# A change to a kernel

A Trainium2 kernel in raw Bass. Each change is traced through the code before it is run; then its result is given, and at the end why.

## The inputs

From the reference program:

~~~python
D_MODEL = 1024
BATCH = 1
SEQ = 512
DEPTH = 1
CTX_LEN = 256
GRID_W = 64
N_MIXERS = 2
EPS = 1e-6
N_MOD = 6
HG_EXPAND = 128
HG_HEADS = D_MODEL // HG_EXPAND
HG_DV = D_MODEL // HG_HEADS
HG_CHUNK = 64
N_HG_PROJ = 5
POOL_WINDOWS = (2, 4, 8, 16)
POOL_GROUPS = len(POOL_WINDOWS)
POOL_GDIM = D_MODEL // POOL_GROUPS
N_EXPERTS = 16
N_EXPERT_GROUPS = 4
EXPERTS_PER_GROUP = N_EXPERTS // N_EXPERT_GROUPS
TOP_K = 2
D_EXPERT = 256
DEPTH_2 = 2
CHUNK = 64
N_CONV_LAYERS = (DEPTH_2 + 1) // 2
N_GDN_LAYERS = DEPTH_2 // 2
CONV_WIDTH = 3
GDN_HEADS = 8
GDN_HEAD_DIM = D_MODEL // GDN_HEADS
GDN_QK_DIM = GDN_HEADS * GDN_HEAD_DIM
GDN_V_DIM = GDN_HEADS * GDN_HEAD_DIM
GDN_CONV_WIDTH = 4
GDN_IN_DIM = 2 * GDN_QK_DIM + 2 * GDN_V_DIM + 2 * GDN_HEADS
N_GROUPS = 8
EXPERTS_PER_GROUP_2 = 8
N_EXPERTS_2 = N_GROUPS * EXPERTS_PER_GROUP_2
D_EXPERT_2 = D_MODEL // 4
D_SHARED = D_MODEL // 2
MOE_BLOCK = 128
NORM_EPS = 1e-6
_drawn_inputs = setup_inputs
def setup_inputs(seed=0):
    out = dict(first_inputs(seed))
    for name, value in second_inputs(seed + 1).items():
        if name != "x":
            out[name + "_2"] = value
    return out
def setup_inputs(seed=0):
    import zlib
    import numpy as np
    out = dict(_drawn_inputs(seed))
    spreads = {}
    factors = {'ctx': 27.267,
     'c_ctx': 6.793,
     'hg_lb_bwd': 2.975,
     'gdn_norm_w_2': 14.11,
     'moe_group_b_2': 5.052,
     'moe_expert_b_2': 5.57,
     'hg_lb_fwd': 4.157}
    for name, (base, spread) in spreads.items():
        noise = np.random.default_rng([zlib.crc32(name.encode()), seed]).standard_normal(out[name].shape)
        drawn = base * np.exp(spread * noise) if base else spread * noise
        out[name] = __import__('jax').numpy.asarray(drawn.astype(out[name].dtype))
    for name, factor in factors.items():
        out[name] = (out[name] * factor).astype(out[name].dtype)
    return out
~~~

## The kernel

This version passes the check below. Parts that the changes do not touch are left out, as marked.

~~~python
F = 1024
NTOK = 512
NCTX = 256
EPS = 1e-6
class Dry:
    def __getattr__(self, name):
        return lambda *a, **k: self
    def __enter__(self):
        return self
    def __exit__(self, *a):
        return False
    def __gt__(self, other):
        return self
class Line:
    def __init__(self, name, sem, marks):
        self.name, self.sem, self.marks = name, sem, marks
    def begin(self, e):
        self.e, self.n, self.passed = e, 0, {}
    def mark(self, *label):
        self.n += 1
        if label:
            self.marks[label] = (self.sem, self.n)
        return self.sem, 1
    def here(self):
        return (self.sem, self.n)
    def end(self, name):
        self.marks["end", name, self.name] = self.here()
    def wait_ge(self, *marks):
        for m in marks:
            if m is not None and m[1] > self.passed.get(m[0], 0):
                self.e.wait_ge(m[0], m[1])
                self.passed[m[0]] = m[1]
    def skip(self, before):
        if before:
            self.e.wait_ge(self.sem, before)
        if self.n > before:
            self.e.sem_inc(self.sem, self.n - before)
class Arrive:
    def __init__(self, sem, marks):
        self.sem, self.marks, self.n = sem, marks, 0
    def next(self, *label):
        self.n += 1
        if label:
            self.marks[label] = (self.sem, 16 * self.n)
        return self.sem, 16
    def skip(self, e, before):
        if before:
            e.wait_ge(self.sem, 16 * before)
        if self.n > before:
            e.sem_inc(self.sem, 16 * (self.n - before))
class Turn:
    def __init__(self, which, held):
        self.which, self.held, self.n = list(which), held, 0
    def take(self, done):
        i = self.which[self.n % len(self.which)]
        self.n += 1
        before, self.held[i] = self.held.get(i), done
        return i, before
def program(nc, I, out):
# ... lines 60 to 73 left out
    def sem(name):
        return ctx.enter_context(nc.semaphore(name))
# ... lines 76 to 78 left out
    for at_, n in ((2048, 2 * 2048), (6 * 2048 + 1024, 1024), (AR0 + 30976, 1024), (2 * 2048, 2 * 2048), (4 * 2048, 4 * 2048), *((AR0 + o, 4096) for o in (6144, 8192, 12288, 16384, 18432, 20480, 27136)),
                   *((AR0 + o, 6144) for o in (0, 17408, 23552))):
        with nc.sbuf_tensor(f"before{at_}", [128, at_], f32):
# ... lines 82 to 92 left out
    iota = sb("iota", [128, 128])
    thr = sb("thr", [128, 24])
    epsc = sb("epsc", [128, 2])
    tok1 = sb("tok1", [128, 4])
    tile128 = sb("tile128", [128, 4])
    wrt = sb("wrt", [128, 584])
    cols = sb("cols", [128, 512])
    sc = sb("sc", [128, 24])
    mod1 = sb("mod1", [128, 96])
    mod2 = sb("mod2", [128, 96])
    nrm = sb("nrm", [128, 64])
    small = sb("small", [128, 256])
    lbc = sb("lbc", [128, 80])
    vec = sb("vec", [128, 432])
    PS = ctx.enter_context(nc.psum_tensor("PS", [128, 8, 512], f32))
    def view(off, *shape):
        n = 1
        for s in shape:
            n *= s
        v = ar[:, off:off + n]
        if len(shape) == 1:
            return v
        names = "abcd"[:len(shape)]
        return v.rearrange(f"p ({' '.join(names)}) -> p {' '.join(names)}", **dict(zip(names, shape)))
    def part(off):
        return second[AR0 + off][:, :].rearrange("p (k n) -> p k n", k=8)
    def bc(a, *shape):
        return a.to_broadcast([a.shape[0], *shape])
    marks, bank_of, slot_of, pair_of = {}, {}, {}, {}
    state = {}
# ... lines 123 to 129 stand in the diff
    d_comb = [sem(f"d_comb{i}") for i in range(8)]
    d_over = [[sem(f"d_over{j}_{i}") for i in range(n)] for j, n in enumerate((7, 8, 8))]
    def at(*label):
        m = marks.get(label)
        if m is None and not state["dry"]:
            raise KeyError(label)
        return m
    def fresh(dry):
        state.clear()
        state["dry"] = dry
        state["slots"], state["banks"], state["pairs"] = {}, {}, {}
        state["ring"] = {i: Arrive(s, marks) for i, s in enumerate(d_ring + d_more)}
        state["d"] = {n: Arrive(s, marks) for n, s in d_sem.items()}
        state["comb"] = [Arrive(s, marks) for s in d_comb]
        state["over"] = [[Arrive(s, marks) for s in row] for row in d_over]
    def D(name):
        return state["d"][name]
    def banks(*which):
        return Turn(which, state["banks"])
    def slots(*which):
        return Turn(which, state["slots"])
    def meet(line, name):
        line.wait_ge(*(at("end", name, o) for o in ("pe", "ve", "ac", "gp") if o != line.name), line.here())
    def bank(*label):
        return PS[:, bank_of.get(label, 0), :]
    def take(turn, *label, done=None):
        bank_of[label], before = turn.take(done or ("ev", *label))
        if before:
            P.wait_ge(at(*before))
        return PS[:, bank_of[label], :]
# ... lines 160 to 174 left out
        V.e.tensor_tensor(o, a, b, op).then_inc(*V.mark(*label))
    def ts(o, a, s1, s2, op0, op1, *label):
        V.wait_ge(V.here())
        if s2 is None:
            V.e.tensor_scalar(o, a, s1, None, op0).then_inc(*V.mark(*label))
        else:
            V.e.tensor_scalar(o, a, s1, s2, op0, op1).then_inc(*V.mark(*label))
    def stt(o, a, s, b, op0, op1, *label):
        V.wait_ge(V.here())
        V.e.scalar_tensor_tensor(o, a, s, b, op0, op1).then_inc(*V.mark(*label))
    def red(o, a, op, *label):
        V.wait_ge(V.here())
        V.e.tensor_reduce(o, a, AX, op).then_inc(*V.mark(*label))
    def cp(o, a, *label):
        V.wait_ge(V.here())
        V.e.tensor_copy(o, a).then_inc(*V.mark(*label))
    def recip(o, a, *label):
        V.wait_ge(V.here())
        V.e.reciprocal(o, a).then_inc(*V.mark(*label))
    def gtt(o, a, b, op, *label):
        G.wait_ge(G.here())
        G.e.tensor_tensor(o, a, b, op).then_inc(*G.mark(*label))
    def gcp(o, a, *label):
        G.wait_ge(G.here())
        G.e.tensor_copy(o, a).then_inc(*G.mark(*label))
    def fill(o, v, *label):
        G.wait_ge(G.here())
        G.e.memset(o, v).then_inc(*G.mark(*label))
    def sel(o, i, pattern, base, cm, *label, op=ALU.is_ge, fillv=0.0):
# ... lines 204 to 210 stand in the diff
        return a.rearrange("p (k n) -> p k n", k=k)
    def load(turn, src, k, done, *label):
        slot_of[label], before = turn.take(done)
        if before:
            S.wait_ge(at(*before))
        S.e.dma_start(unit(*label, k=k), src).then_inc(*state["ring"][slot_of[label]].next("ld", *label))
    def cols_of(w, c0):
        return w[:, c0:c0 + 256].rearrange("(k p) n -> p k n", p=128)
    def load2(turn, src, *label):
        load(turn, src, 8, ("lo", *label), *label)
    def pair(*label):
        i = pair_of.get(label, 0)
        return [second[4 * 2048][:, (2 * i + j) * 2048:(2 * i + j + 1) * 2048].rearrange("p (k n) -> p k n", k=8) for j in range(2)]
    def high(done, *label):
        pair_of[label], before = state["pairs"]["turn"].take(done)
        A.wait_ge(at("ld", *label), at(*before) if before else None)
        act(pair(*label)[0], unit(*label), ACT.Copy, "hi", *label)
    def low(*label):
        hi, lo = pair(*label)
        V.wait_ge(at("ld", *label), at("hi", *label))
        tt(lo, unit(*label), hi.bitcast(f32), ALU.subtract, "lo", *label)
    def rsqrt(s, n, *label):
        act(s, s, ACT.Ln, scale=1.0 / n, bias=epsc[:, 0:1])
        act(s, s, ACT.Exp, *label, scale=-0.5)
    crep = [view(15104 + 256 * i, 8, 32) for i in range(2)]
    stage = view(16384, 4, 128)
    xl = view(20480, 4, F)
    xc = view(24576, 2, F)
    rows = lambda v: v.rearrange("(r p) -> r p", p=128)
# ... lines 240 to 306 left out
        G.e.iota(ioti, pattern=[[1, 128]], base=0, channel_multiplier=0).then_inc(*G.mark())
# ... lines 308 to 317 left out
    MODS = [(I["w_mod"][0], 0, 2, colA[:, BM:BM + 48], m1)]
    MODS += [(I["ada_w_2"][i], 1, 1, colB[:, 48 * i:48 * i + 48], m2[i].unsqueeze(2)) for i in range(2)]
    def mod_sp(n, turn):
        c, r = 1024 * (n % 24 // 4), 256 * (n % 4)
        load(turn, MODS[n // 24][0][r:r + 256, c:c + 1024].rearrange("(k p) n -> p k n", p=128), 2, ("ps", "mod", n), "mod", n)
# ... lines 323 to 342 left out
    def mod_ve(g):
        _, _, nv, bias, dest = MODS[g // 6]
# ... lines 345 to 351 left out
    def first_sp():
# ... lines 353 to 357 left out
        turn = slots(*range(8))
# ... lines 359 to 363 left out
        turn = state["all"] = banks(0, 1, 2, 4, 5, 6, 7)
# ... lines 365 to 425 left out
    def value_sp():
        turn = slots(0, 1)
        turn.n = 1
# ... lines 429 to 436 left out
        turn = state["all"]
# ... lines 438 to 532 left out
    MODS_OF = [[] for _ in range(16)]
# ... lines 534 to 544 left out
    def hgrn_sp():
# ... lines 546 to 549 left out
        turn = slots(0, 4)
        state["slots"][4] = ("ps", "modt", 2)
# ... lines 552 to 554 left out
        for it in range(16):
            if it == 15:
                state["slots"].update({s_: ("ps", "z", 15) for s_ in (1, 2, 3)})
                load2(slots(1), cols_of(w_in, 4 * F), "g", 0)
# ... lines 559 to 593 left out
        turn = state["body"]
# ... lines 595 to 632 left out
    def hgrn_pe():
        state["q"], state["zl"], state["z"], state["body"] = banks(0), banks(1), banks(2), banks(*range(4, 8))
        for _ in proj_pe(0):
            pass
        for _ in proj_pe(1):
# ... lines 638 to 720 left out
    def hgrn_ac():
        splits_ac(0)
        splits_ac(1)
        for _ in elem_ac(0):
# ... lines 725 to 801 left out
    def states_ve(it):
# ... lines 803 to 806 left out
        before = None
        for s0 in (0, 4):
# ... lines 809 to 811 left out
            for x_, t in enumerate(some):
# ... lines 813 to 818 left out
                else:
                    stt(dst, before, dec[i][:, t:t + 1], kv, ALU.mult, ALU.add, *label)
                before = dst
# ... lines 822 to 830 left out
    def hgrn_ve():
        splits_ve(0)
        splits_ve(1)
        for _ in elem_ve(0):
# ... lines 835 to 871 left out
    def hgrn_gp():
# ... lines 873 to 875 left out
        for it in range(16):
            for _ in elem_gp(it):
                pass
    def transposed2_pe(src, name, turn, *before):
        P.wait_ge(*before)
# ... lines 881 to 904 left out
    def row_gp(col, diag, name, *before):
        G.wait_ge(*before)
# ... lines 907 to 938 left out
    def gate_sp():
        turn = slots(0, 1)
# ... lines 941 to 945 left out
        turn = slots(2, 3, 0)
        for s_ in (2, 3):
            state["slots"][s_] = ("ps", "g", 3, 1)
# ... lines 949 to 958 left out
        turn = state["all"]
        P.end("hgrn")
        meet(P, "hgrn")
        turn = state["all"] = banks(*ALL)
# ... lines 963 to 1057 left out
    def norm_x(name, t):
        A.wait_ge(at("sq2", name, t))
        act(XN[:, t, :], x[:, t, :], ACT.Copy, "xn", name, t, scale=rs[:, 4 + t:5 + t])
    def norm_mixed_ve(name, t):
        V.wait_ge(at("sq2", name, t))
# ... lines 1063 to 1081 left out
    def again_ac(name, t):
        A.wait_ge(at("x", name, t))
        square(x[:, t, :], 4 + t, "sq2", name, t)
    def norm1_ac():
        for t in range(6):
            if t < 4:
                A.wait_ge(at("x1", 3, t // 2))
                square(x[:, t, :], 4 + t, "sq2", "h", t)
# ... lines 1090 to 1127 left out
    class Moe:
        def __init__(self, i, before, NE, ab_, weights, shared, gate_col, router):
            self.i, self.before, self.NE, self.ab, self.weights, self.shared = i, before, NE, ab_, weights, shared
            self.gate_col, self.router = gate_col, router
            self.G_, self.C, self.NTH, self.NOV = (1, 128, 3, 7) if i == 0 else (4, 32, 15, 32)
            self.W = self.C
            self.NS, self.NV = NE // self.G_, self.NOV // self.G_
            self.NB = self.NS + self.NV
            self.y_d, self.NY = y_ds[NE], (NE + self.NOV) * self.C
            self.th = thr[:, 16:16 + self.NTH] if self.G_ == 1 else thr[:, 0:self.NTH]
            self.NR = 16 if i == 0 else 73
            self.place = RT0
            self.wr = wrt[:, 0:8 * self.NR].rearrange("p (k n) -> p k n", n=self.NR)
            self.hs2 = [slice(self.W * h, self.W * h + self.W) for h in range(self.G_)]
            tmp, NB, NOV = self.tmp, self.NB, self.NOV
            self.R = self.G_ * self.C
            ng, eg = (4, 4) if i == 0 else (8, 8)
            self.eg = eg
            self.el, self.elm = tmp(4, NE), tmp(4, NE)
            self.oh = tmp(8, NE)
            self.M = tmp(5 * NE // 2).bitcast(bf16).rearrange("p (t n) -> p t n", n=NE)
            self.es, self.o1, self.c1 = (tmp(4, eg) for _ in range(3))
            self.m12, self.v12, self.w12 = tmp(4, 2), tmp(4, 2), tmp(4, 2)
            self.mg, self.mx4, self.ohg, self.t3 = tmp(4), tmp(4), tmp(4, ng), tmp(4, ng)
            if i == 0:
                self.L, self.t1, self.t2 = tmp(4, 16), tmp(16), tmp(16)
            else:
                self.gl, self.psel, self.sgate = tmp(4, 8), tmp(4), tmp(4)
            self.nov, self.ove, self.ovs, self.cn = (tmp(NE) for _ in range(4))
            self.pp, self.ee, self.oo, self.bb, self.ff, self.hh, self.rr, self.uu = (tmp(4, 2) for _ in range(8))
            self.yi = tmp(4, 2).bitcast(i32)
            self.tz, self.idx = tmp(NB), tmp(NB).bitcast(i32)
            self.ei, self.eii, self.nvi = tmp(NOV), tmp(NOV).bitcast(i32), tmp(1).bitcast(i32)
            self.ybuf = [view(o + 1024 * j, F) for o, k in ((16384, 4), (14336, 2), (29768, 2)) for j in range(k)]
            self.bias = lbc[:, 0:self.NR]
            self.place_b = PLACE[f"gb{i - 1}"] if i else None
            self.rate, self.gap = (self.G_ + 1) // 2, 2
            self.after = ("ps", {"h": "wo", "c": "co", "g": "go"}[before], 3, 1)
        def tmp(self, *shape):
            n = 1
            for s in shape:
                n *= s
            o = view(self.place, *shape)
            self.place += n
            assert self.place <= 14336
            return o
    MO = [Moe(0, "h", 16, abm[0], (I["moe_w_gate"][0], I["moe_w_up"][0], I["moe_w_down"][0]), None, m1[:, 40:48, 0], [I["router_w"]])]
    for i in range(2):
        MO.append(Moe(i + 1, "cg"[i], 64, abm[i + 1], (I["moe_w_gate_2"][i], I["moe_w_up_2"][i], I["moe_w_down_2"][i]),
                      (I["shared_w_gate_2"][i], I["shared_w_up_2"][i], I["shared_w_down_2"][i]), gts[i][1],
                      [I["moe_group_w_2"][i], I["moe_expert_w_2"][i], I["shared_gate_w_2"][i]]))
    def maybe(line, cond, body, *arrivals):
        n0, passed, a0 = line.n, dict(line.passed), [a.n for a in arrivals]
        with line.e.If(cond):
            body()
        with line.e.Else():
            line.skip(n0)
            for a, b in zip(arrivals, a0):
                a.skip(line.e, b)
        line.passed = passed
    def count_of(m, line):
        line.wait_ge(at("ei", m.i))
        return line.e.value_load(m.nvi[0:1, 0:1], min_val=0, max_val=m.NOV)
    def overflow(m, line, count, body, *arrivals):
        def every():
            for j in range(m.NV):
                maybe(line, count > m.G_ * j, lambda: body(m.NS + j), *arrivals)
        maybe(line, count > 0, every, *arrivals)
    def router_sp(m):
        if m.i:
            S.wait_ge(at("ps", "L", m.i - 1))
        c = 0
        for src in m.router:
# ... lines 1201 to 1209 stand in the diff
    def moe_load_more(m, turn, n, count):
        ring_ = [state["ring"][i] for i in range(8)]
        for w in range(3):
            for h in range(m.G_):
                j = m.G_ * (n - m.NS) + h
                wt, k = m.weights[w], (8, 8, 2)[w]
                def fetch():
                    src = None
                    if not state["dry"]:
                        e = S.e.value_load(m.eii[0:1, j:j + 1], min_val=0, max_val=m.NE - 1)
                        src = wt[bass.ds(e, 1)].rearrange("a (p k) n -> p (a k) n", p=128)
                    load(turn, src, k, done_with(m, n, w), "m", m.i, n, w, h)
                if h:
                    maybe(S, count > j, fetch, *ring_)
                else:
                    fetch()
    def shared_sp(m, n):
        sgw, suw, sdw = m.shared
        when = lambda k: n == k // m.rate
        wide = lambda w, p: w[:, 256 * p:256 * p + 256].rearrange("(p k) n -> p k n", p=128)
        down = lambda j: sdw[256 * j:256 * j + 256, :].rearrange("(k p) n -> p k n", p=128)
        if n == -2:
            state["slots"][8] = m.after
            load(slots(8), wide(sgw, 0), 8, ("ps", "sh", m.i, 0, 1, 0), "sh", m.i, 0, 0)
        if n == -1:
            S.wait_ge(at("xn_d", m.i), at("ps", "h2T", m.i, 3, 1))
            state["slots"][9] = state["slots"][10] = None
            load(slots(9), wide(suw, 0), 8, ("ps", "sh", m.i, 0, 1, 1), "sh", m.i, 0, 1)
            load(slots(10), wide(sgw, 1), 8, ("ps", "sh", m.i, 1, 1, 0), "sh", m.i, 1, 0)
        if when(6):
            load(slots(8), wide(suw, 1), 8, ("ps", "sh", m.i, 1, 1, 1), "sh", m.i, 1, 1)
            state["slots"][11] = ("idx2", m.i)
            load(slots(11), down(0), 2, ("ps", "sd", m.i, 3, 1), "sd", m.i, 0)
        if when(8):
# ... lines 1244 to 1254 stand in the diff
            if 0 < n < m.NS - 1:
                moe_load(m, turn, n + 1, (0, 1))
            if m.shared:
                shared_sp(m, n)
            if n == 4 and m.i < 2:
                router_sp(MO[m.i + 1])
        count = count_of(m, S)
        moe_load(m, turn, m.NS - 1, (2,))
        overflow(m, S, count, lambda n: moe_load_more(m, turn, n, count), *(state["ring"][i] for i in range(8)))
        S.wait_ge(at("comb", m.i, 7))
    def turn_pe(m, n):
        turn = state["units"]
        ba, bb = take(turn, "ta", m.i, n), take(turn, "tb", m.i, n)
        P.wait_ge(at("xg", m.i, n))
        for k in range(8):
            i = tr((ba, bb)[k // 4][:, (k % 4) * 128:(k % 4) * 128 + 128], XG[n % 3][:, k * 128:(k + 1) * 128])
        i.then_inc(*P.mark("ps", "turn", m.i, n))
    def gate_up_pe(m, n):
        turn = state["units"]
        b2 = take(turn, "gu", m.i, n, 0), take(turn, "gu", m.i, n, 1)
        P.wait_ge(at("ev", "ta", m.i, n), at("ev", "tb", m.i, n))
        for w, b in enumerate(b2):
            P.wait_ge(*(at("ld", "m", m.i, n, w, h) for h in range(m.G_)))
            us = [unit("m", m.i, n, w, h) for h in range(m.G_)]
            for k in range(8):
                for h in range(m.G_):
                    i = mm(b[m.hs2[h], 0:256], XGT[n % 2][:, k, m.C * h:m.C * h + m.W], us[h][:, k, :], k == 0, k == 7)
            i.then_inc(*P.mark("ps", "gu", m.i, n, w))
    def hidden_pe(m, n):
        b = take(state["units"], "hid", m.i, n)
        P.wait_ge(at("ev", "gu", m.i, n, 1))
# ... lines 1286 to 1288 left out
    def down_pe(m, n):
        turn = state["units"]
        b2 = take(turn, "down", m.i, n, 0), take(turn, "down", m.i, n, 1)
        P.wait_ge(at("ev", "hid", m.i, n), *(at("ld", "m", m.i, n, 2, h) for h in range(m.G_)))
        us = [unit("m", m.i, n, 2, h, k=2) for h in range(m.G_)]
        for f, b in enumerate(b2):
            for k in range(2):
                for h in range(m.G_):
                    i = mm(b[m.hs2[h], :], AT[n % 2][:, k, m.hs2[h]], us[h][:, k, f * 512:(f + 1) * 512], k == 0, k == 1)
        i.then_inc(*P.mark("ps", "down", m.i, n))
    def shared_pe(m):
        turn = state["side"]
        for p in range(2):
            for f in range(2):
                for w in range(2):
                    b, u = take(turn, "sh", m.i, p, f, w), unit("sh", m.i, p, w)
                    P.wait_ge(at("ld", "sh", m.i, p, w))
# ... lines 1306 to 1310 left out
                    i.then_inc(*P.mark("ps", "sh", m.i, p, f, w))
                    yield
        for t in range(4):
            for n in range(2):
                b = take(turn, "sd", m.i, t, n)
                P.wait_ge(at("ld", "sd", m.i, 0), at("ld", "sd", m.i, 1), at("ev", "sh", m.i, 1, 1, 1))
# ... lines 1317 to 1348 left out
        b = take(state["units"], "pos", m.i)
        o = b[:, 0:5 * m.NE].rearrange("p (t n) -> p t n", n=m.NE)
        M = m.M
        P.wait_ge(at("M", m.i), at("mz", m.i))
        mm(o[:, 0:5], trib[:, :], M[:, 0:5], True, False)
        mm(o[:, 1:5], onesb[:, :], M[:, 0:4], False, False)
        mm(o[:, 2:5], onesb[:, :], M[:, 0:3], False, False)
        mm(o[:, 3:5], onesb[:, :], M[:, 0:2], False, False)
        mm(o[:, 4:5], onesb[:, :], M[:, 0:1], False, True).then_inc(*P.mark("ps", "pos", m.i))
    def tokens_pe(m, name, n0, n1):
        b = take(state["units"], name, m.i, done=({"tok": "idx", "tok2": "idx2"}[name], m.i))
        o = b[0:m.R, 0:n1 - n0]
        op3, _, obp, obt = one_hots(m, n1 - n0)
        P.wait_ge(at("oh" + name, m.i))
        for n in range(8):
            mm(o, op3[:, n, :], obp[:, n, :], n == 0, False)
            i = mm(o, op3[:, n, :], obt[:, n, :], False, n == 7)
        i.then_inc(*P.mark("ps", name, m.i))
    def moe_pe(m):
        some, state["units"], state["side"] = banks(*range(7)), banks(*range(6)), banks(6, 7)
        take(banks(7), "L", m.i)
        for t in range(4):
            b2 = take(some, "h2T", m.i, t, 0), take(some, "h2T", m.i, t, 1)
            P.wait_ge(at("xn", m.before, t))
            for k in range(8):
                i = tr(b2[k // 4][:, (k % 4) * 128:(k % 4) * 128 + 128], XN[:, t, k * 128:(k + 1) * 128])
                if k % 4 == 3:
                    i.then_inc(*P.mark("ps", "h2T", m.i, t, k // 4))
            if t:
                logits_pe(m, t - 1)
        logits_pe(m, 3).then_inc(*P.mark("ps", "L", m.i))
        more = shared_pe(m) if m.shared else iter(())
        positions_pe(m)
        next(more, None)
        tokens_pe(m, "tok", 0, m.NS)
        for _ in range(m.gap - 1):
            next(more, None)
        turn_pe(m, 0)
        for n in range(m.NS):
            gate_up_pe(m, n)
            if n:
                hidden_pe(m, n - 1)
            if n + 1 < m.NS:
                turn_pe(m, n + 1)
            if n:
                down_pe(m, n - 1)
            for _ in range(m.rate):
                next(more, None)
            if n == 1:
                tokens_pe(m, "tok2", m.NS, m.NB)
            if n == 3:
                row_pe(DIAG, ("row", m.i), state["side"])
            if n == 6 and m.i == 0:
                row_pe(DIAG, "frow", state["side"])
        count = count_of(m, P)
        hidden_pe(m, m.NS - 1)
        for _ in more:
            pass
        down_pe(m, m.NS - 1)
        def one(n):
            turn_pe(m, n)
            gate_up_pe(m, n)
            hidden_pe(m, n)
            down_pe(m, n)
        overflow(m, P, count, one)
    def turn_ve(m, n):
        i, b = n % 2, bank("ta", m.i, n)
        V.wait_ge(at("ps", "turn", m.i, n), at("ps", "gu", m.i, n - 2, 1) if n > 1 else None)
        for k in range(4):
            ts(XGT[i][:, k, :], b[:, k * 128:(k + 1) * 128], m.ab[:, k:k + 1], m.ab[:, 8 + k:9 + k], ALU.mult, ALU.add, "ev", "ta", m.i, n)
    def gate_up_ve(m, n):
        V.wait_ge(at("ps", "gu", m.i, n, 1), at("ev", "gu", m.i, n, 0), at("ps", "hid", m.i, n - 2) if n > 1 else None)
        tt(AA[n % 2].rearrange("s (k p) -> s k p", k=2), SG[n % 2].rearrange("s (p k) -> s k p", k=2),
           bank("gu", m.i, n, 1)[:, 0:256].rearrange("s (p k) -> s k p", k=2), ALU.mult, "ev", "gu", m.i, n, 1)
    def hidden_ve(m, n):
        V.wait_ge(at("ps", "hid", m.i, n), at("ps", "down", m.i, n - 2) if n > 1 else None)
        cp(AT[n % 2], bank("hid", m.i, n)[:, 0:256].rearrange("p (f s) -> p f s", s=128), "ev", "hid", m.i, n)
    def down_ve(m, n):
        V.wait_ge(at("ps", "down", m.i, n), at("y", m.i, n - 2) if n > 1 else None)
        cp(YB[n % 2][:, 0:512], bank("down", m.i, n, 0), "ev", "down", m.i, n, 0)
    SO = view(8192, 4, F)
    def shared_ve(m):
        for p in range(2):
            for f in range(2):
                yield from steps(3)
                o = SHA[:, 2 * p + f, :]
                V.wait_ge(at("ps", "sh", m.i, p, f, 1), at("ev", "sh", m.i, p, f, 0))
                tt(o, o, bank("sh", m.i, p, f, 1), ALU.mult, "ev", "sh", m.i, p, f, 1)
# ... lines 1437 to 1442 left out
    def steps(n):
        for _ in range(n):
# ... lines 1445 to 1459 left out
    def unit_of(m):
        if m.G_ == 1:
# ... lines 1462 to 1466 left out
        V.e.tensor_single_scalar(hi, hi, m.G_ - 1, ALU.bitwise_and).then_inc(*V.mark())
        cp(m.ff, hi)
        tt(m.uu, m.ee, m.ff, ALU.subtract)
        ts(m.uu, m.uu, 1.0 / m.G_, None, ALU.mult, None)
        ts(m.ff, m.ff, float(m.C), None, ALU.mult, None)
    def unit_hots(m, n0, n1, *label):
        n = n1 - n0
        _, oba, obp, obt = one_hots(m, n)
# ... lines 1475 to 1478 left out
    def row_hots(m, *label):
        op3 = one_hots(m, 1)[0]
        if m.G_ > 1:
# ... lines 1482 to 1576 left out
            red(f8(m.oo), cand, ALU.add)
        elif step == 1:
            pp, ee, oo, bb, ff = m.pp, m.ee, m.oo, m.bb, m.ff
            big = RTX[:, 1024:1024 + 8 * NTH].rearrange("p (e n) -> p e n", n=NTH)
            tt(big, bc(f8(pp).unsqueeze(2), 8, NTH), bc(m.th.unsqueeze(1), 8, NTH), ALU.is_ge)
            red(f8(bb), big, ALU.add)
            stt(pp, bb, -float(m.C), pp, ALU.mult, ALU.add)
            ts(ff, bb, 1.0, None, ALU.min, None)
            stt(oo, bb, float(NE - 1), oo, ALU.add, ALU.add)
            tt(oo, oo, ee, ALU.subtract)
            tt(oo, oo, ff, ALU.mult)
            tt(ee, ee, oo, ALU.add)
            stt(m.yi, ee, float(m.C), pp, ALU.mult, ALU.add, "yi", m.i)
            unit_of(m)
            unit_hots(m, m.NS, m.NB)
            cp(m.rr, pp)
            row_hots(m, "ohtok2", m.i)
        elif step == 2:
            big = RTX[:, 0:NOV * NE].rearrange("p (j e) -> p j e", e=NE)
            V.wait_ge(at("ps", "tok2", m.i))
            tt(big, bc(m.ove.unsqueeze(1), NOV, NE), bc(iota[:, 0:NOV].unsqueeze(2), NOV, NE), ALU.is_le)
            red(m.ei, big, ALU.add)
            ts(m.eii, m.ei, float(NE - 1), None, ALU.min, None)
            cp(m.nvi, m.ove[:, NE - 1:NE], "ei", m.i)
            index_ve(m, "tok2", m.NS, m.NB, "idx2")
    def h2T_ve(m, t):
        V.wait_ge(at("ps", "h2T", m.i, t, 0))
        cp(H2T[:, 0:4, t * 128:(t + 1) * 128], bank("h2T", m.i, t, 0).rearrange("p (k s) -> p k s", s=128), "ev", "h2T", m.i, t, 0)
    def moe_ve(m):
        route_ve(m)
# ... lines 1607 to 1614 stand in the diff
            gate_up_ve(m, n)
            if n:
                hidden_ve(m, n - 1)
            if n + 1 < m.NS:
                turn_ve(m, n + 1)
            if n:
                down_ve(m, n - 1)
            if n < 2:
                more_places_ve(m, n + 1)
            for _ in range(m.rate):
                next(more, None)
        count = count_of(m, V)
        hidden_ve(m, m.NS - 1)
        for _ in more:
            pass
        down_ve(m, m.NS - 1)
        def one(n):
            turn_ve(m, n)
            gate_up_ve(m, n)
            hidden_ve(m, n)
            down_ve(m, n)
        overflow(m, V, count, one)
        def mix(t):
            if m.shared is None:
                V.wait_ge(at("a0", t))
            else:
                V.wait_ge(at("comb", m.i, 2 * t))
                stt(XN[:, t, :], m.ybuf[2 * t], m.w12[:, t, 0:1], SO[:, t, :], ALU.mult, ALU.add)
            V.wait_ge(at("comb", m.i, 2 * t + 1))
            stt(XN[:, t, :], m.ybuf[2 * t + 1], m.w12[:, t, 1:2], XN[:, t, :], ALU.mult, ALU.add, "mix", m.i, t)
            if m.i == 0:
                tt(XN[:, t, :], XN[:, t, :], GROW, ALU.mult)
                tt(x[:, t, :], x[:, t, :], XN[:, t, :], ALU.add, "mix", m.i, t)
        def final(t):
            V.wait_ge(at("sq", "m0", t))
            stt(x[:, t, :], x[:, t, :], rs[:, t:t + 1], FROW, ALU.mult, ALU.mult, "x", "m0", t)
        V.wait_ge(at("ev", ("row", m.i), 1), at("ev", "frow", 1) if m.i == 0 else None)
        tiles_ve(mix, final if m.i == 0 else lambda t: post_ve(f"m{m.i}", t))
    def turn_ac(m, n):
        i, b = n % 2, bank("tb", m.i, n)
        A.wait_ge(at("ps", "turn", m.i, n), at("ps", "gu", m.i, n - 2, 1) if n > 1 else None)
        for k in range(4, 8):
            act(XGT[i][:, k, :], b[:, (k - 4) * 128:(k - 3) * 128], ACT.Identity, "ev", "tb", m.i, n, scale=m.ab[:, k:k + 1], bias=m.ab[:, 8 + k:9 + k])
    def gate_up_ac(m, n):
        A.wait_ge(at("ps", "gu", m.i, n, 0), at("ev", "gu", m.i, n - 2, 1) if n > 1 else None)
        act(SG[n % 2], bank("gu", m.i, n, 0)[:, 0:256], ACT.Silu, "ev", "gu", m.i, n, 0)
    def down_ac(m, n):
        A.wait_ge(at("ps", "down", m.i, n), at("y", m.i, n - 2) if n > 1 else None)
        act(YB[n % 2][:, 512:1024], bank("down", m.i, n, 1), ACT.Copy, "ev", "down", m.i, n, 1)
        A.wait_ge(at("ev", "down", m.i, n, 0), A.here())
        A.e.dma_start(m.y_d[128 * n:128 * n + 128, :], YB[n % 2]).then_inc(*D(f"y{n % 2}").next("y", m.i, n))
    def shared_ac(m):
# ... lines 1667 to 1673 stand in the diff
        A.wait_ge(at("xn", m.before, t))
        A.e.dma_start(xn_d[128 * t:128 * t + 128, :], XN[:, t, :]).then_inc(*D(f"xn_d{m.i}").next("xn_d", m.i))
        A.wait_ge(at("ps", "h2T", m.i, t, 1))
        act(H2T[:, 4:8, t * 128:(t + 1) * 128], bank("h2T", m.i, t, 1).rearrange("p (k s) -> p k s", s=128), ACT.Copy, "ev", "h2T", m.i, t, 1)
    def moe_ac(m):
        A.wait_ge(at("ld", "abp"))
        if m.i == 0:
            A.wait_ge(at("ev", "L", m.i))
            act(m.L, m.L, ACT.Exp, "Le", scale=-1.0)
        else:
            A.wait_ge(at("ps", "L", m.i))
            for k in range(8):
                act(H2T[:, k, :], H2T[:, k, :], ACT.Identity, "h2", m.i, k, scale=m.ab[:, k:k + 1], bias=m.ab[:, 8 + k:9 + k])
            A.wait_ge(at("v2", m.i))
            act(m.gl, m.gl, ACT.Exp)
# ... lines 1689 to 1696 stand in the diff
            if n == m.NS - 1:
                for _ in more:
                    pass
                tables()
            if n + 1 < m.NS:
                turn_ac(m, n + 1)
            if n:
                down_ac(m, n - 1)
            for _ in range(m.rate):
                next(more, None)
            if n == 3:
                row_ac(GROW, ("row", m.i))
            if n == 6 and m.i == 0:
                row_ac(FROW, "frow")
        count = count_of(m, A)
        down_ac(m, m.NS - 1)
        def one(n):
            turn_ac(m, n)
            gate_up_ac(m, n)
            tables()
            down_ac(m, n)
        overflow(m, A, count, one, D("y0"), D("y1"))
        name = f"m{m.i}"
        if m.i == 0:
            A.wait_ge(at("w12", m.i))
            for t in range(4):
                A.wait_ge(at("comb", m.i, 2 * t))
                act(XN[:, t, :], m.ybuf[2 * t], ACT.Copy, "a0", t, scale=m.w12[:, t, 0:1])
        def first(t):
            A.wait_ge(at("mix", m.i, t))
            square(x[:, t, :] if m.i == 0 else XN[:, t, :], t, "sq", name, t)
        def stored(t):
            A.wait_ge(at("x", name, t))
            A.e.dma_start(out[0, t * 128:(t + 1) * 128, :], x[:, t, :]).then_inc(*D("out").next("out"))
        tiles_ac(name if m.i < 2 else None, first, (lambda t: again_ac(name, t)) if m.i < 2 else stored)
    def gather_gp(m, n):
        d = D(f"xg{n % 3}") if n < m.NS else state["over"][m.i][n - m.NS]
        G.wait_ge(at("idx" if n < m.NS else "idx2", m.i), at("xn_d", m.i), at("zx", m.i), at("ps", "turn", m.i, n - 3) if n > 2 else None)
        G.e.indirect_dma_start(
            out=XG[n % 3][0:m.G_ * m.C], out_offset=None, in_=xn_d,
            in_offset=bass.IndirectOffsetOnAxis(ap=m.idx[0:m.G_ * m.C, n:n + 1], axis=0),
            bounds_check=NTOK - 1, oob_is_err=False).then_inc(*d.next("xg", m.i, n))
    def moe_gp(m):
        G.wait_ge(at(*m.after))
        fill(m.M[:, 4:5], 0.0, "mz", m.i)
        for o in XG:
            fill(o, 0.0, "zx", m.i)
# ... lines 1744 to 1750 stand in the diff
        count = count_of(m, G)
        overflow(m, G, count, lambda n: gather_gp(m, n))
        G.wait_ge(at("yi", m.i), at("y", m.i, m.NB - 2), at("y", m.i, m.NB - 1))
        for i in range(8):
            G.e.indirect_dma_start(
                out=m.ybuf[i], out_offset=None, in_=m.y_d, in_offset=bass.IndirectOffsetOnAxis(ap=m.yi[:, i // 2, i % 2:i % 2 + 1], axis=0),
                bounds_check=m.NY - 1, oob_is_err=False).then_inc(*state["comb"][i].next("comb", m.i, i))
    wc = I["conv_in_w_2"][0]
    hc2 = part(18432), part(27136)
    YT = view(12288, 8, 512)
    y2 = part(8192), part(12288)
    CG = [view(16384 + 512 * i, 512) for i in range(2)]
    U = [view(17408 + 512 * i, 512) for i in range(2)]
    cw = lambda i, f: colB[:, 96 + 8 * i + f:97 + 8 * i + f]
    TODO = [(p, s) for p in range(4) for s in (1, 2, 0)]
    def weights_of(ws, mine):
        for n, w in enumerate(ws):
            if n + 1 < len(ws):
                mine(ws[n + 1])
            yield n
    CVS = [("cv", n) for n in range(12)] + [("co", 0)]
    def last_of(w):
        return ("ps", "cv", w[1], 1) if w[0] == "cv" else ("ps", w[0], w[1], 1)
    def conv_sp():
        turn = slots(0, 1, 2, 3)
        for n, (p, s) in enumerate(TODO):
            load2(turn, cols_of(wc, F * s + 256 * p), "cv", n)
        for u in range(4):
            load2(turn, cols_of(I["conv_out_w_2"][0], 256 * u), "co", u)
        state["slots"].update({s: ("ps", "co", 3, 1) for s in (4, 5, 6, 7)})
    def conv_pe():
        turn = state["all"]
        transposed2_pe(XN, "c0", turn, at("xn", "m0", 3))
        for n, (p, s) in enumerate(TODO):
            wp = pair("cv", n)
            P.wait_ge(at("hi", "cv", n), at("lo", "cv", n))
            b2 = take(turn, "cv", n, 0), take(turn, "cv", n, 1)
            for f, b in enumerate(b2):
# ... lines 1789 to 1792 left out
                i.then_inc(*P.mark("ps", "cv", n, f))
# ... lines 1794 to 1799 left out
    def conv_ve():
        low("cv", 0)
        transposed2_ve(hc2, "c0", abn[0][0], H2T)
        for n in weights_of(CVS, lambda w: low(*w)):
# ... lines 1804 to 1806 left out
            for f in range(2):
                ft = 2 * p + f
                b, u, y = bank("cv", n, f), U[f], YT[:, ft, :]
                if s == 2:
                    V.wait_ge(at("ps", "cv", n, f), at("ev", "cv", n - 1, f))
                    tt(u, CG[f], b, ALU.mult, "ev", "cv", n, f)
# ... lines 1813 to 1815 left out
                elif s == 0:
                    V.wait_ge(at("ps", "cv", n, f))
                    tt(y, y, b, ALU.mult, "ev", "cv", n, f)
# ... lines 1819 to 1830 left out
    def conv_ac():
        A.wait_ge(at("ps", "down", 0, MO[0].NB - 1))
        state["pairs"]["turn"] = Turn((0, 1), {})
        high(last_of(("cv", 0)), "cv", 0)
        transposed2_ac(hc2, "c0", abn[0][0], H2T)
        for n in weights_of(CVS, lambda w: high(last_of(w), *w)):
# ... lines 1837 to 1839 left out
            for f in range(2):
                ft = 2 * p + f
                if s == 1:
                    A.wait_ge(at("ps", "cv", n, f), at("ev", "cv", n - 2, f) if p else at("lo", "c0", 7))
                    act(CG[f], bank("cv", n, f), ACT.Copy, "ev", "cv", n, f)
                elif s == 0:
                    A.wait_ge(at("ev", "cv", n, f))
# ... lines 1847 to 1881 left out
    beta, gg, g1 = (tl(4, 8) for _ in range(3))
    gcP, gkP, beP, egP = (tl(8, 4) for _ in range(4))
    ea = tl(8)
    decs = tl(8, 8)
    Ts = [[[rtl(512) for _ in range(3)] for _ in range(2)],
# ... lines 1887 to 1890 left out
    DS, P4, P2, NT, NN, XX, XQ, DC = (rtl(8, 64) for _ in range(8))
# ... lines 1892 to 1906 left out
        turn = state["all"]
# ... lines 1908 to 1919 left out
        turn = state["all"]
# ... lines 1921 to 1996 left out
    def weave(gates, sol, norm, units):
        E, U = gates(), units()
        for _ in range(12):
# ... lines 2000 to 2002 left out
        for _ in range(8):
            next(N, None)
            next(U)
        for _ in N:
            pass
        for i in range(4):
            N = norm(i + 1) if i < 3 else iter(())
            for n, _ in enumerate(sol(i)):
# ... lines 2011 to 2014 left out
            for _ in N:
                pass
        for _ in U:
            pass
    def heads_sp():
        for j, (s, h) in enumerate(GW):
            S.wait_ge(at("lo", "gw", j - 2) if j > 1 else at(*state["slots"][0]))
# ... lines 2022 to 2067 left out
        turn, T = state["sol"], Ts[i % 2]
# ... lines 2069 to 2228 left out
    def high_unit(j):
        A.wait_ge(at("ld", "gw", j), at("ps", "pre", j - 2) if j > 1 else at(*state["before gdn"][j]))
# ... lines 2231 to 2345 left out
    def chunks_pe():
        for n in range(8):
# ... lines 2348 to 2362 left out
            for f in range(2):
                P.wait_ge(at("ev", "rc", n - 1, f) if n else None, at("vn", n, f) if n else None)
# ... lines 2365 to 2371 left out
                i.then_inc(*P.mark("ps", "rc", n, f))
        state["banks"].update({0: ("vn", 7, 0), 1: ("vn", 7, 1), 2: ("ev", "rc", 7, 0), 3: ("ev", "rc", 7, 1), 4: ("s", 7, 0), 5: ("s", 7, 0), 6: ("s", 7, 1), 7: ("s", 7, 1)})
        turn = state["all"] = banks(4, 5, 6, 7, 0, 1, 2, 3)
# ... lines 2375 to 2406 left out
    def chunks_ve():
        g2 = lambda a: a.rearrange("p (g n) -> p g n", g=2)
        j2 = lambda b: b[:, 0:256].rearrange("p (j d) -> p j d", d=128)
        for n in range(8):
            for f in range(2):
                if n:
                    V.wait_ge(at("ps", "ra", n, f), at("ps", "rc", n - 2, f) if n > 2 else None)
                    tt(vn[n % 2][:, 2 * f:2 * f + 2, :], j2(RA[f]), Uu[:, 2 * f:2 * f + 2, n, :], ALU.add, "vn", n, f)
            if n < 7:
                for f in range(2):
                    V.wait_ge(at("ps", "rb", n, f), at("ps", "rc", n - 1, f) if n else None)
# ... lines 2418 to 2446 left out
    def chunks_ac():
# ... lines 2448 to 2450 left out
        for n in range(8):
            for f in range(2):
                A.wait_ge(at("ps", "rc", n, f))
                act(oR[:, n, 2 * f:2 * f + 2, :], RC[f][:, 0:256].rearrange("p (j d) -> p j d", d=128), ACT.Copy, "ev", "rc", n, f)
# ... lines 2455 to 2481 left out
    def gdn_sp():
        S.e.dma_start(WBA[:, :, 0:16], wi[:, 4096:4112].rearrange("(k p) n -> p k n", p=128), allow_slow_non_contiguous=True).then_inc(*D("wba").next("ld", "wba"))
        state["before gdn"] = [state["slots"][s_] for s_ in (1, 2)]
        heads_sp()
        w_out = I["gdn_out_w_2"][0]
        state["slots"][0] = ("lo", "gw", 31)
        load2(slots(0), cols_of(w_out, 0), "go", 0)
        S.wait_ge(*(at("end", "heads", o) for o in ("pe", "ve", "ac", "gp")))
        state["slots"][3] = None
        turn = slots(3, 0)
# ... lines 2492 to 2495 left out
        state["slots"].update({s_: ("ps", "rc", 7, 1) for s_ in (1, 2)})
        state["slots"].update({s_: ("ps", "go", 3, 1) for s_ in (4, 5, 6, 7)})
    def sync(e):
# ... lines 2499 to 2504 left out
        state["slots"].update({s: ("ps", "wo", 3, 1) for s in (4, 5, 6, 7)})
        moe_sp(MO[0], slots(4, 5, 6, 7, 0, 1, 2, 3))
        conv_sp()
        moe_sp(MO[1], slots(4, 5, 6, 7, 0, 1, 2, 3))
        gdn_sp()
        moe_sp(MO[2], slots(1, 2, 3, 0, 4, 5, 6, 7))
# ... lines 2511 to 2593 left out
~~~

## The check

Each version is built for the chip and then run in the instruction-level simulator with its race detector on. The run must end, and the outputs must be finite and agree with the reference within bounds. A version can fail by a data race, a semaphore race, a deadlock, NaN or inf, wrong values, a read of memory that it has not written, or a refusal by the build. The simulator fills memory that was never written with NaN and refuses most reads of bytes that still belong to an earlier tile. The race detector takes semaphore waits and drains, with what follows from them, as order. Queue order serves between TensorE's matmuls and transposes, except in the row-tile case below; on another engine it does not order a compute instruction's write after an earlier compute instruction's read, whatever the distance. It also counts as data races, when nothing orders them, two engines on one PSUM bank and 32-partition quadrant, reads included; two matmuls from different row tiles of one tiling mode into one bank and quadrant; and two Pool instructions in which different Q7 cores both read or both write the same 16 partitions, the cores being counted from each operand's start partition. A wait on an engine's compute instruction covers its earlier compute instructions. Most reads of SBUF or PSUM bytes last written under another tensor's name are refused, padding included.

## Change 1, to the kernel above

~~~diff
--- before.py
+++ after.py
@@ -123,7 +123,7 @@
     P, V, A, G = (Line(n, sem(n + "_done"), marks) for n in ("pe", "ve", "ac", "gp"))
     S = Line("sp", None, marks)
     d_ring = [sem(f"d_ring{i}") for i in range(8)]
-    d_more = [sem(f"d_more{i}") for i in range(4)]
+    d_more = [sem(f"d_more{i}") for i in range(7)]
     names_of_loads = ("xc", "xl", "stage", "rows", "z0", "z1", "zq", "x", "wba", "x2", "router0", "router1", "router2",
                       "xn_d0", "xn_d1", "xn_d2", "y0", "y1", "xg0", "xg1", "xg2", "x_d", "out", "zero", "ab_d", "abp")
     d_sem = {n: sem("d_" + n) for n in names_of_loads}
@@ -204,7 +204,7 @@
         G.wait_ge(G.here())
         G.e.affine_select(out=o, in_=i, pattern=pattern, compare_op=op, fill=fillv,
                           base=base, channel_multiplier=cm).then_inc(*G.mark(*label))
-    EXTRA = {8: 14336, 9: 4096, 10: 6144, 11: 29768}
+    EXTRA = {8: 14336, 9: 4096, 10: 6144, 11: 29768, 12: 23040, 13: 27136, 14: 25088}
     def unit(*label, k=8):
         s = slot_of.get(label, 0)
         a = ring[:, s * 2048:(s + 1) * 2048] if s < RINGN else view(EXTRA[s], 2048)
@@ -1201,9 +1201,15 @@
             n = src.shape[1]
             S.e.dma_start(m.wr[:, :, c:c + n], src.rearrange("(p k) n -> p k n", p=128), allow_slow_non_contiguous=True).then_inc(*D(f"router{m.i}").next("router", m.i))
             c += n
-    def moe_load(m, turn, n, ws):
+    def first_gates_sp(m, hs_):
+        free = {12: ("ps", "cv", 11, 1) if m.i == 1 else ("ps", "rc", 7, 1), 14: ("sq2", m.before, 3)}
+        free[13] = free[12]
+        for h in hs_:
+            state["slots"][12 + h] = free[12 + h]
+            load(slots(12 + h), m.weights[0][h].rearrange("(p k) n -> p k n", p=128), 8, done_with(m, 0, 0), "m", m.i, 0, 0, h)
+    def moe_load(m, turn, n, ws, hs_=None):
         for w in ws:
-            for h in range(m.G_):
+            for h in hs_ or range(m.G_):
                 load(turn, m.weights[w][m.G_ * n + h].rearrange("(p k) n -> p k n", p=128), (8, 8, 2)[w], done_with(m, n, w), "m", m.i, n, w, h)
     def done_with(m, n, w):
         return ("ps", "down", m.i, n) if w == 2 else ("ps", "gu", m.i, n, w)
@@ -1244,11 +1250,18 @@
             load(slots(9), down(1), 2, ("ps", "sd", m.i, 3, 1), "sd", m.i, 1)
     def moe_sp(m, turn):
         if m.shared:
+            first_gates_sp(m, (0, 1))
             shared_sp(m, -2)
-        moe_load(m, turn, 0, (0, 1))
-        if m.shared:
+            moe_load(m, turn, 0, (0,), (3,))
+            moe_load(m, turn, 0, (1,))
+            moe_load(m, turn, 1, (0,), (0, 1, 2))
+            first_gates_sp(m, (2,))
             shared_sp(m, -1)
-        moe_load(m, turn, 1, (0, 1))
+            moe_load(m, turn, 1, (0,), (3,))
+            moe_load(m, turn, 1, (1,))
+        else:
+            moe_load(m, turn, 0, (0, 1))
+            moe_load(m, turn, 1, (0, 1))
         for n in range(m.NS):
             if n:
                 moe_load(m, turn, n - 1, (2,))
@@ -1607,8 +1620,6 @@
         gates_of_ve(m, 0)
         more_places_ve(m, 0)
         more = shared_ve(m) if m.shared else iter(())
-        for _ in range(m.gap):
-            next(more, None)
         turn_ve(m, 0)
         gates_of_ve(m, 1)
         for n in range(m.NS):
@@ -1667,7 +1678,7 @@
         for p in range(2):
             for f in range(2):
                 yield
-                A.wait_ge(at("ps", "sh", m.i, p, f, 0))
+                A.wait_ge(at("ps", "sh", m.i, p, f, 0), at("ps", "gu", m.i, 0, 0))
                 act(SHA[:, 2 * p + f, :], bank("sh", m.i, p, f, 0), ACT.Silu, "ev", "sh", m.i, p, f, 0)
                 yield from steps(3)
     def h2T_ac(m, t):
@@ -1689,8 +1700,6 @@
             act(m.sgate, m.sgate, ACT.Exp, scale=-1.0)
             act(m.v12[:, :, 1], m.v12[:, :, 1], ACT.Exp, "v2e", m.i)
         more = shared_ac(m) if m.shared else iter(())
-        for _ in range(m.gap):
-            next(more, None)
         turn_ac(m, 0)
         for n in range(m.NS):
             gate_up_ac(m, n)
@@ -1744,7 +1753,7 @@
         for n in range(m.NS):
             gather_gp(m, n)
             if n == 3:
-                G.wait_ge(at("sq2", m.before, 3))
+                G.wait_ge(at("sq2", m.before, 3), at("ps", "gu", m.i, 0, 0))
                 row_gp(m.gate_col, DIAG, ("row", m.i))
             if n == 6 and m.i == 0:
                 row_gp(colD[:, 64:72], DIAG, "frow", at("ps", ("row", m.i), 1))
~~~

### Trace

1. The hunks in order.
   - `d_more` grows from 4 to 7 semaphores, so `state["ring"]` runs to index 14.
   - `EXTRA` gains 12 at 23040, 13 at 27136 and 14 at 25088, each 2048 words of `ar`.
   - `first_gates_sp` is new, and `moe_load` gains `hs_`.
   - `moe_sp` gets a new load order for the shared MoEs (m.i = 1, 2).
   - `moe_ve` loses its `m.gap` (2) advances of `more`.
   - `shared_ac` also waits for gu 0 0.
   - `moe_ac` loses its two advances.
   - `moe_gp` also waits for gu 0 0 before `row_gp` writes DIAG at n = 3.

2. Semaphores. The printed ones are 4 + 8 + 7 + 26 + 8 + 23 = 76, against 256 on the core. Slots 12 to 14 each have an `Arrive`, and one load is outstanding on each at a time. This closes.

3. Do the ring slots still rotate legally? For m.i = 1 the turn is 4,5,6,7,0,1,2,3.
   - Unit 0: gate h3 takes 4, and the up weights take 5,6,7,0.
   - Unit 1: gates h0..2 take 1,2,3. Then h3 takes 4 (held by gu 0 0), and the ups take 5,6,7,0 (held by gu 0 1).
   - The down weights of unit 0 take 1,2,3,4, held by gu 1 0. The PE issues `gate_up_pe(m, 1)` before `down_pe(m, 0)`, so this does not lock.
   - Unit 2: gates take 5,6,7,0 (held by gu 1 1), ups take 1,2,3,4 (held by down 0). `down_pe(0)` precedes `gate_up_pe(2)`.
   - Middle and end: the pattern is the old one shifted by three places. `S.wait_ge(at("comb", m.i, 7))` orders what SP issues afterwards. Slots are sound.

4. Are the new bytes free? Slot 13 covers the start of `hc2[1]` at 27136, whose readers are the cv matmuls. `free[13]` is cv 11 1, the last of them. Slot 14 waits for sq2 3. The definitions of SHA, DIAG, XG and XGT are left out, so their overlap with 23040..29184 cannot be settled. The added gu 0 0 waits cover SHA and DIAG, and YB, SG and AA are written only after gu 0 0. XG is zero-filled early at an unseen address, so that part stays open.

5. Removed advances. Which deliveries move? With G_ = 4, `rate` is 2.
   - `shared_ac` yields once, issues a silu, then yields three times. Silu 1 falls on advance 2, silu 2 on 6, silu 3 on 10.
   - Before, two advances came ahead of the loop, so after trip n there were 2n + 4. Now there are 2n + 2.
   - Silu 3 is (p,f) = (1,0). It was issued at n = 3 and is now issued at n = 4.
   - `shared_ve` multiplies on advances 4, 8, 12. The second moves from n = 2 to n = 3.
   - `moe_pe` keeps its own two early advances, so it stays at 2n + 4.

6. How much does one PE advance issue? Lines 1306 to 1310 are left out. Suppose one advance issues a whole (p,f,w).
   - In the passing code, advance 6 at n = 1 would be (1,0,1) on bank 7, needing the vector product of (0,1), which came on advance 8 at V's n = 2.
   - V reaches that only after `gate_up_ve(m, 2)`, which needs later PE work. That would lock the passing version.
   - So each (p,f,w) must take more than one advance. Two advances match the four-advance period of the consumers. The PE then takes (0,0,0) on 1, (0,0,1) on 3, (0,1,0) on 5, (0,1,1) on 7 and (1,0,0) on 9.

7. Do the ordinary side-bank takes survive?
   - (0,1,0) at PE n = 1 wants silu 1, now in A's n = 0.
   - (0,1,1) at n = 2 wants vector product 1, now in V's n = 1.
   - (1,0,0) at n = 3 wants silu 2 on advance 6, in A's n = 2.
   - These takes stay ahead of their need, so the shared chain alone does not lock.

8. The other user of `state["side"]` is `row_pe(DIAG, ("row", m.i), state["side"])` at n = 3, after the PE's tenth advance.
   - The row is 1024 wide and is evacuated in parts 0 and 1, as `at("ev", ("row", m.i), 1)` shows, so it needs two banks.
   - The shared takes so far are 6,7,6,7,6. Row part 0 takes bank 7, held by ev sh (0,1,1). V produces that on advance 8, now in its n = 3, whose inputs the PE has already issued.
   - Row part 1 takes bank 6, held by ev sh (1,0,0), which is silu 3.

9. When can ScalarE issue silu 3 now? After trip n = 3 it has made 8 advances. Next in its order comes `row_ac(GROW, ("row", m.i))`, which reads the row banks and so needs both row products. Only then does n = 4 begin, with `gate_up_ac(m, 4)` waiting for ps gu 4 0, and silu 3 follows on advance 10.
   - PE: row part 1 waits for silu 3, and gu 4 is issued only after the row.
   - ScalarE: the row evacuation and gu 4 0 wait for the PE before silu 3.
   - That is a cycle. In the old code silu 3 came on advance 10 within n = 3, just before `row_ac`, so the two removed advances were exactly the margin.

10. Can anything rescue it? The added gu 0 0 waits are met at the first unit. The `row_gp` wait for gu 0 0 is also met. MO[0] has no shared expert, so it is unaffected. The cycle arises first in MO[1] and depends on no timing. The body of `row_pe` is left out, but the two-part labels support the two takes.

11. Weighing. Slot rotation and semaphore counts hold. The overlap of the new regions with XG stays unproved and would be a race or wrong data. The bank cycle in MO[1] at n = 3 holds on every schedule, given the PE pacing deduced in step 6. The forecast is that the run stops there, with the PE waiting for bank 6 and ScalarE waiting for the row.

Verdict before the run: it deadlocks (chance of passing: 20 in 100).

### Result

The version deadlocked.

~~~text
DeadlockException: Deadlock detected!
simulate(): machine quiescent with 9 timeline(s) still parked — deadlock:
  Core 0: PE waits for ACT, ACT waits for PE.
  The program has branches, so an instruction said to be still to come may never run.
  Core 0: PE is stuck at I-13158 (Matmult, kernel.py:161): ac_done (Sem102) is 743 and must be >= 751. ACT I-29809 (Activation, kernel.py:170) would add 1, but comes 1 instruction after I-29808, where ACT is stuck; 598 more instructions would add to it.
  Core 0: ACT is stuck at I-29808 (EventSemaphore, just before kernel.py:170): pe_done (Sem100) is 469 and must be >= 470. PE I-13158 (Matmult, kernel.py:161) would add 1, but PE is stuck at it; 514 more instructions would add to it.
  Core 0: SP is stuck at I-926 (DMACopy, kernel.py:216): pe_done (Sem100) is 469 and must be >= 471. PE I-13158 (Matmult, kernel.py:161) would add 1, but PE is stuck at it; 514 more instructions would add to it.
  Core 0: DVE is stuck at I-24284 (EventSemaphore, just before kernel.py:175): pe_done (Sem100) is 469 and must be >= 472. PE I-13158 (Matmult, kernel.py:161) would add 1, but PE is stuck at it; 514 more instructions would add to it.
  Core 0: PL is stuck at I-27197 (RegisterMove, just before kernel.py:1744): pe_done (Sem100) is 469 and must be >= 474. PE I-13158 (Matmult, kernel.py:161) would add 1, but PE is stuck at it; 514 more instructions would add to it.
~~~

## Trying a fix

Step 9 found it. PE waits for silu 3: `ac_done` 743 plus row part 1, gate 4, four of `turn_ac`, `down_ac` and the silu makes 751. ACT waits for row part 1, `pe_done` 470. SP, DVE and PL wait for PE marks behind it: 471, 472 and 474.

~~~diff
--- before.py
+++ after.py
@@ -1633,5 +1633,5 @@
             if n < 2:
                 more_places_ve(m, n + 1)
-            for _ in range(m.rate):
+            for _ in range(m.rate if n else m.rate + m.gap):
                 next(more, None)
         count = count_of(m, V)
@@ -1712,5 +1712,5 @@
             if n:
                 down_ac(m, n - 1)
-            for _ in range(m.rate):
+            for _ in range(m.rate if n else m.rate + m.gap):
                 next(more, None)
             if n == 3:
~~~

Both consumers regain 2n + 4 advances from trip 0, so silu 3 precedes `row_ac` again. Silu 1 now follows `turn_ac(m, 1)`, when gu 0 0 and its inputs need nothing further from ScalarE, so the added wait cannot lock. No mark count or space changes. The risk left is a race or wrong value that the lock hid: the bytes of slots 12 to 14 in MO[1], and above all in MO[2], rest on layouts left out. Chance of passing: 80 in 100.

The patched version passed the check.

The run confirms that the patched version ends, with right values and no race found; it was not run on a chip. The patch cures the cycle and keeps the early gate loads, the later start of the shared work and the gu 0 0 waits. Its price is four advances in trip 0 on ScalarE and VectorE. The `moe_ve` hunk is not proven needed, since neither hunk ran alone, and no other printed place needs mending.

## Why change 1 failed

The rule is in the printed code: `take` makes the PE wait for the bank's last evacuation, so the engine that issues that evacuation may not, ahead of it, wait for a product that the PE issues only after the take. Before the change, ScalarE's two advances ahead of the loop matched the PE's own two, and silu 3 came before `row_ac` in trip 3.

A chip would hang too, since the semaphore waits are unsatisfiable.

The trace in hindsight. Steps 8 and 9 decided it and hold: banks 7 and 6 for the row, silu 3 on advance 10, and 8 advances made by ScalarE.

Step 6 deduced the two-advance PE pacing around left-out lines, and the counts fit it. Step 5's vector advances 4, 8, 12 also rest on left-out lines, but the stuck pair does not need them. Step 8 inferred the two row takes from labels.

Step 4's doubt about XG over the new slots is settled for the simulator by the patched version, which keeps those slots and has no race there. The slot rotation of step 3 and the semaphores of step 2 also stand in that version.

To carry over. When advances are removed, added or moved in interleaved generators on some engines only, recount for each engine which piece is issued before every other user of the shared bank rotation, here the row product, and check that the evacuation it waits for comes before that engine's own wait on the new product.
